# A change to a kernel

A Trainium2 kernel in Tile for eight cores. Each change is traced through the code before it is run; then its result is given, and at the end why.

## The inputs

From the reference program:

~~~python
D_MODEL = 1024
BATCH = 1
SEQ = 512
DEPTH = 2
HEAD_DIM = 64
N_HEADS = D_MODEL // HEAD_DIM
N_SB_HEADS = N_HEADS // 2
N_DIL_HEADS = N_HEADS - N_SB_HEADS
N_FOX_HEADS = N_HEADS
D_ATTN = N_HEADS * HEAD_DIM
D_FF = -(-8 * D_MODEL // (3 * 256)) * 256
ROPE_THETA = 500000.0
ROT_DIM = HEAD_DIM // 4
Q_BLOCK = 128
DIL_PATTERNS = ((128, 1), (512, 4), (2048, 16))
RMS_EPS = 1e-5
N_EVEN = (DEPTH + 1) // 2
N_ODD = DEPTH // 2
kernel_name = "hybrid_stickbreak_dilated_fox_trunk"
_drawn_inputs = setup_float32
def setup_float32(seed: int = 0) -> dict:
    key = jax.random.key(0)
    ks = jax.random.split(key, 12)
    f32 = jnp.float32
    res_scale = (2.0 * DEPTH) ** -0.5
    x = jax.random.normal(ks[0], (BATCH, SEQ, D_MODEL), f32)
    norm_mix = 1.0 + 0.02 * jax.random.normal(ks[1], (DEPTH, D_MODEL), f32)
    w_qkv_even = jax.random.normal(ks[2], (N_EVEN, D_MODEL, 3 * D_ATTN), f32) * D_MODEL ** -0.5
    w_o_even = jax.random.normal(ks[3], (N_EVEN, D_ATTN, D_MODEL), f32) * (D_ATTN ** -0.5 * res_scale)
    w_qkvf_odd = jax.random.normal(ks[4], (N_ODD, D_MODEL, 3 * D_ATTN + N_FOX_HEADS), f32) * D_MODEL ** -0.5
    b_forget = jax.random.uniform(ks[5], (N_ODD, N_FOX_HEADS), f32, minval=1.0, maxval=4.0)
    w_o_odd = jax.random.normal(ks[6], (N_ODD, D_ATTN, D_MODEL), f32) * (D_ATTN ** -0.5 * res_scale)
    norm_ffn = 1.0 + 0.02 * jax.random.normal(ks[7], (DEPTH, D_MODEL), f32)
    w_ffn_in = jax.random.normal(ks[8], (DEPTH, D_MODEL, 2 * D_FF), f32) * D_MODEL ** -0.5
    w_ffn_out = jax.random.normal(ks[9], (DEPTH, D_FF, D_MODEL), f32) * (D_FF ** -0.5 * res_scale)
    norm_final = 1.0 + 0.02 * jax.random.normal(ks[10], (D_MODEL,), f32)
    return {"x": x, "norm_mix": norm_mix, "w_qkv_even": w_qkv_even, "w_o_even": w_o_even,
            "w_qkvf_odd": w_qkvf_odd, "b_forget": b_forget, "w_o_odd": w_o_odd,
            "norm_ffn": norm_ffn, "w_ffn_in": w_ffn_in, "w_ffn_out": w_ffn_out,
            "norm_final": norm_final}
def setup_float32(seed=0):
    import zlib
    import numpy as np
    out = dict(_drawn_inputs(seed))
    spreads = {}
    factors = {'norm_mix': 6.966, 'norm_ffn': 4.958, 'norm_final': 2.922}
    for name, (base, spread) in spreads.items():
        noise = np.random.default_rng([zlib.crc32(name.encode()), seed]).standard_normal(out[name].shape)
        drawn = base * np.exp(spread * noise) if base else spread * noise
        out[name] = __import__('jax').numpy.asarray(drawn.astype(out[name].dtype))
    for name, factor in factors.items():
        out[name] = (out[name] * factor).astype(out[name].dtype)
    return out
def setup_inputs():
    return {k: jnp.asarray(v).astype(jnp.bfloat16) for k, v in setup_float32(0).items()}
~~~

## The kernel

This version passes the check below.

~~~python
import math
import numpy as np
import concourse.bass as bass
from concourse import mybir
from concourse.kernels.custom_comms.mesh import tile_mesh_allgather_device
G = [list(range(8))]
F16 = mybir.dt.float16
BF16 = mybir.dt.bfloat16
F32 = mybir.dt.float32
ACT = mybir.ActivationFunctionType
ALU = mybir.AluOpType
AX = mybir.AxisListType
NEG = -1.0e30
SEQ = 512
EPS = 1e-5
CORES = ("core_a", "core_b", "hbm")
def input_shard_spec():
    return {
        "w_o_even": (None, None, CORES),
        "w_o_odd": (None, None, CORES),
        "w_ffn_out": (None, None, CORES),
        "norm_final": (CORES,),
        "norm_ffn": (None, CORES),
    }
def _bf16(a):
    import ml_dtypes
    return np.asarray(a, np.float32).astype(ml_dtypes.bfloat16)
def _constants():
    p = np.arange(128)[:, None]
    c128 = np.arange(128)[None, :]
    c512 = np.arange(512)[None, :]
    c16 = {}
    c16["ident"] = (p == c128) * 1.0
    c16["nident"] = (p == c128) * -1.0
    c16["nstri"] = (p > c128) * -1.0
    c16["nones"] = np.full((128, 128), -1.0)
    c16["ftri"] = (p <= c512) * 1.0
    sel = np.zeros((128, 256))
    for r in range(4):
        sel[r, (r // 2) * 128:(r // 2) * 128 + 128] = 1.0
        sel[32 + r, (r // 2) * 128:(r // 2) * 128 + 128] = 1.0
    c16["sel"] = sel
    perm = np.zeros((128, 32))
    for d in range(8):
        perm[64 + d + 8, d] = -1.0
        perm[64 + d, d + 8] = 1.0
    c16["perm"] = perm
    inv = 500000.0 ** (-np.arange(8, dtype=np.float32) * 2.0 / 16)
    ang = np.arange(512, dtype=np.float32)[None, :] * inv[:, None].astype(np.float32)
    cos = np.ones((128, 512))
    sin = np.zeros((128, 512))
    cos[64:72] = np.cos(ang)
    cos[72:80] = np.cos(ang)
    sin[64:72] = np.sin(ang)
    sin[72:80] = np.sin(ang)
    c16["cos"] = cos
    c16["sin"] = sin
    cb = {}
    delta = 384 + p - c512
    cnt = (delta >= 0) * ((delta <= 128) * 1 + (delta % 4 == 0) * 1 + (delta % 16 == 0) * 1)
    t = np.where(cnt > 0, np.log(np.maximum(cnt, 1)), NEG)
    hi = np.asarray(_bf16(t), np.float32)
    cb["mdi"] = hi
    cb["mdilo"] = np.where(cnt > 0, t - hi, 0.0)
    cb["msb"] = np.where(c128 > p, 0.0, NEG)
    cb["mfi"] = np.where(c128 <= p, 0.0, NEG)
    return c16, cb
def kernel(tc, ins, outs):
    nc = tc.nc
    PE, DVE, SC, GP, SP = nc.tensor, nc.vector, nc.scalar, nc.gpsimd, nc.sync
    pid = SP.partition_id()
    def after(ld, ins_):
        tc.add_manual_dep(
            ld.ins, ins_.ins.name,
            mybir.DependencyInfo(mybir.DependencyClass.Sync, mybir.DependencyReason.DATA),
            reason="load issue order",
        )
    def mm(out, lhsT, rhs, start, stop, **k):
        return PE.matmul(out, lhsT, rhs, start=start, stop=stop, skip_group_check=True, **k)
    with tc.sbuf_pool(name="const", bufs=1) as cp, tc.sbuf_pool(name="w", bufs=1) as wp, \
            tc.sbuf_pool(name="act", bufs=1) as ap, tc.sbuf_pool(name="tmp", bufs=3) as tp, \
            tc.psum_pool(name="ps", bufs=8) as pp:
        def bank(dt=F32):
            return pp.tile([128, 512 if dt == F32 else 1024], dt, name="bank", tag="bank")
        def preload(name, prev):
            i = SC.preload_act_table_set(name)
            if prev is not None:
                after(i, prev)
            return i
        c16, cb = _constants()
        identb = cp.tile([128, 128], BF16, name="identb")
        SC.dma_start(out=identb[:], in_=nc.inline_tensor(_bf16(np.eye(128)), name="cid")[:, :])
        xr = ap.tile([128, 4, 1024], BF16, name="xr")
        xs = ins["x"][0].rearrange("(t p) d -> p t d", p=128)
        for t in range(4):
            [SP, SC][t % 2].dma_start(out=xr[:, t], in_=xs[:, t])
        gcol = cp.tile([128, 8], BF16, name="gcol")
        gnx = cp.tile([128, 4], BF16, name="gnx")
        with nc.allow_non_contiguous_dma("tiny"):
            SC.dma_start(out=gcol[:], in_=ins["norm_mix"][0].rearrange("(k p) -> p k", p=128))
        gcol32 = cp.tile([128, 8], F32, name="gcol32")
        GP.tensor_copy(gcol32[:], gcol[:])
        wqkv0 = wp.tile([128, 8, 3, 2, 64], BF16, name="wqkv0")
        src = ins["w_qkv_even"][0].rearrange("(k p) f -> p k f", p=128)
        for t in range(3):
            for g in range(2):
                SP.dma_start(out=wqkv0[:, :, t, g], in_=src[:, :, bass.ds(pid * 64 + t * 1024 + g * 512, 64)])
        n16 = sum(v.shape[1] for v in c16.values())
        nb = sum(v.shape[1] for v in cb.values())
        a16 = nc.inline_tensor(np.concatenate(list(c16.values()), 1).astype(np.float16), name="ca16")
        ab = nc.inline_tensor(_bf16(np.concatenate(list(cb.values()), 1)), name="cab")
        t16 = cp.tile([128, n16], F16, name="t16")
        tb_ = cp.tile([128, nb], BF16, name="tb_")
        SP.dma_start(out=tb_[:], in_=ab[:, :])
        SP.dma_start(out=t16[:], in_=a16[:, :])
        preload("natural_log_exp_and_others", None)
        C = {}
        for tl, d in ((t16, c16), (tb_, cb)):
            o = 0
            for n, v in d.items():
                C[n] = tl[:, o:o + v.shape[1]]
                o += v.shape[1]
        xo = ap.tile([128, 4, 128], BF16, name="xo")
        SP.dma_start(out=xo[:], in_=xs[:, :, bass.ds(pid * 128, 128)])
        with nc.allow_non_contiguous_dma("tiny"):
            SP.dma_start(out=gnx[:, 0:2], in_=ins["norm_ffn"].rearrange("l p -> p l"))
            SP.dma_start(out=gnx[:, 2:3], in_=ins["norm_mix"][1:2, bass.ds(pid * 128, 128)].rearrange("l p -> p l"))
        gn = cp.tile([128, 4], F32, name="gn")
        GP.tensor_copy(gn[:, 0:3], gnx[:, 0:3])
        ident32 = cp.tile([128, 128], F32, name="ident32")
        GP.tensor_scalar(ident32[:], identb[:], 1.0, None, ALU.mult)
        nident32 = cp.tile([128, 128], F32, name="nident32")
        GP.tensor_scalar(nident32[:], identb[:], -1.0, None, ALU.mult)
        ones32 = cp.tile([128, 128], F32, name="ones32")
        GP.memset(ones32[:], 1.0)
        onesb = cp.tile([128, 1], BF16, name="onesb")
        GP.memset(onesb[:], 1.0)
        epst = cp.tile([128, 1], F32, name="epst")
        GP.memset(epst[:], EPS)
        onet = cp.tile([128, 1], F32, name="onet")
        GP.memset(onet[:], 1.0)
        r12 = cp.tile([128, SEQ], BF16, name="r12")
        GP.memset(r12[:], 0.0)
        def ld_(gate, **k):
            ld = SP.dma_start(**k)
            if gate is not None:
                after(ld, gate)
        def load_o(l, gate):
            w = wp.tile([128, 8, 128], BF16, name="wo%d" % l)
            if l == 0:
                s = ins["w_o_even"][0].rearrange("(a r p) f -> a p r f", a=2, p=64)
                for a in range(2):
                    ld_(gate, out=w[a * 64:(a + 1) * 64], in_=s[a])
            else:
                ld_(gate, out=w[:], in_=ins["w_o_odd"][0].rearrange("(r p) f -> p r f", p=128))
            return w
        def load_in(l, gate):
            w = wp.tile([128, 8, 2, 352], BF16, name="win%d" % l)
            s = ins["w_ffn_in"][l].rearrange("(k p) f -> p k f", p=128)
            for a in range(2):
                for h in range(2):
                    ld_(gate, out=w[:, 4 * h:4 * h + 4, a], in_=s[:, 4 * h:4 * h + 4, bass.ds(pid * 352 + a * 2816, 352)])
            return w
        def load_out(l, gate):
            w = wp.tile([128, 8, 3, 128], BF16, name="wout%d" % l)
            s = ins["w_ffn_out"][l].rearrange("(r f) d -> f r d", r=8)
            for m in range(3):
                nr = 128 if m < 2 else 96
                ld_(gate, out=w[0:nr, :, m], in_=s[m * 128:m * 128 + nr])
            return w
        wo0 = load_o(0, None)
        win0 = load_in(0, None)
        wout0 = load_out(0, None)
        def allgather(dst, srct, stream=None, pat="R p f -> S p R f"):
            tile_mesh_allgather_device(tc, dst, srct, pat, replica_groups=G, stream=stream)
        HALF = (slice(0, 256), slice(256, 512))
        ssx = tp.tile([128, 4], F32, name="ssx", bufs=1)
        for t in range(4):
            jk = tp.tile([128, 1024], BF16, name="jk", tag="jk", bufs=1)
            SC.activation(jk[:], xr[:, t], ACT.Square, accum_out=ssx[:, t:t + 1])
        xg = ap.tile([128, 8, SEQ], F16, name="xg")
        tps = [bank(BF16) for _ in range(4)]
        for t in range(4):
            for k in range(8):
                PE.transpose(tps[k // 2][:, (k % 2) * 512 + t * 128:(k % 2) * 512 + (t + 1) * 128],
                             xr[:, t, k * 128:(k + 1) * 128], identb[:])
        for k in range(8):
            v = tps[k // 2][:, (k % 2) * 512:(k % 2) * 512 + 512]
            DVE.tensor_scalar(xg[:, k], v, gcol32[:, k:k + 1], None, ALU.mult)
        rcol0 = tp.tile([128, 4], F32, name="rcol0", bufs=1)
        SC.activation(rcol0[:], ssx[:], ACT.Ln, bias=epst[:], scale=1.0 / 1024)
        last = SC.activation(rcol0[:], rcol0[:], ACT.Exp, scale=-0.5)
        preload("softplus", last)
        psq, psk = bank(), bank()
        for k in range(8):
            mm(psq[:], wqkv0[:, k, 0].rearrange("p g c -> p (g c)"), xg[:, k], k == 0, k == 7)
        for k in range(8):
            mm(psk[:], wqkv0[:, k, 1].rearrange("p g c -> p (g c)"), xg[:, k], k == 0, k == 7)
        psr = bank()
        for t in range(4):
            dg = tp.tile([128, 128], F32, name="dg32", tag="dg32", bufs=4)
            DVE.tensor_scalar(dg[:], ident32[:], rcol0[:, t:t + 1], None, ALU.mult)
            mm(psr[:, t * 128:(t + 1) * 128], ones32[:], dg[:], True, True)
        rstd0 = ap.tile([128, SEQ], F32, name="rstd0")
        DVE.tensor_copy(rstd0[:], psr[:])
        psv = bank()
        for t in range(4):
            for k in range(8):
                mm(psv[:, t * 128:(t + 1) * 128], xg[:, k, t * 128:(t + 1) * 128],
                   wqkv0[:, k, 2].rearrange("p g c -> p (g c)"), k == 0, k == 7)
        q16 = ap.tile([128, SEQ], F16, name="q16")
        k16 = ap.tile([128, SEQ], F16, name="k16")
        DVE.scalar_tensor_tensor(q16[:], psq[:], 0.125, rstd0[:], ALU.mult, ALU.mult)
        DVE.tensor_tensor(k16[:], psk[:], rstd0[:], ALU.mult)
        vt = ap.tile([128, 4, 128], F16, name="vt")
        SBG = {"a": [(1, 128, 0, 128), (0, 0, 128, 256)],
               "b": [(3, 384, 0, 128), (2, 256, 128, 256)],
               "c": [(1, 256, 0, 256), (0, 256, 256, 256)]}
        l16, m16 = {}, {}
        for gname, blks in SBG.items():
            z = bank()
            w = sum(b_[3] for b_ in blks)
            for jb, i0, c, n in blks:
                diag = i0 == jb * 128
                mm(z[:, c:c + n], k16[0:64, jb * 128:(jb + 1) * 128], q16[0:64, i0:i0 + n], True, not diag)
                if diag:
                    mm(z[:, c:c + 128], C["ident"], C["msb"], False, True)
            for d, sgn, e in ((l16, 1.0, GP), (m16, -1.0, DVE)):
                t32 = ap.tile([128, 512], F32, name="sp32" + gname, tag="sp32", bufs=4)
                last = SC.activation(t32[:, 0:w], z[:, 0:w], ACT.Softplus, scale=sgn)
                d[gname] = ap.tile([128, w], F16, name="sp16%s%d" % (gname, sgn > 0))
                e.tensor_scalar(d[gname][:], t32[:, 0:w], 60000.0, None, ALU.min)
        preload("natural_log_exp_and_others", last)
        for x_ in (q16, k16):
            ps = bank()
            mm(ps[64:96, :], C["perm"][64:96, :], x_[64:96, :], True, True)
            t2 = tp.tile([128, SEQ], F16, name="rt2", tag="rt2", bufs=2)
            GP.tensor_tensor(t2[64:96, :], x_[64:96, :], C["cos"][64:96, :], ALU.mult)
            t1 = tp.tile([128, SEQ], F16, name="rt1", tag="rt1", bufs=2)
            DVE.tensor_tensor(t1[64:96, :], ps[64:96, :], C["sin"][64:96, :], ALU.mult)
            DVE.tensor_tensor(x_[64:96, :], t1[64:96, :], t2[64:96, :], ALU.add)
        for t in range(4):
            SC.activation(vt[:, t], psv[:, t * 128:(t + 1) * 128], ACT.Copy, scale=rcol0[:, t:t + 1])
        def sm_scores(zi, o, hs, ib, qt, kt, bias):
            n = 128 * (ib + 1)
            mm(zi[:, o:o + n], qt[hs, ib * 128:(ib + 1) * 128], kt[hs, 0:n], True, False)
            bias(zi[:, o:o + n], n, ib)
        def sm_exp(zi, o, ib):
            n = 128 * (ib + 1)
            nm = tp.tile([128, 1], F32, name="nm", tag="nm", bufs=8)
            DVE.tensor_reduce(nm[:], zi[:, o:o + n], AX.X, ALU.max, negate=True)
            p = tp.tile([128, SEQ], F16, name="p", tag="p", bufs=6)
            l = tp.tile([128, 1], F32, name="l", tag="l", bufs=8)
            SC.activation(p[:, 0:n], zi[:, o:o + n], ACT.Exp, bias=nm[:], accum_out=l[:])
            rl = tp.tile([128, 1], F32, name="rl", tag="rl", bufs=8)
            DVE.reciprocal(rl[:], l[:])
            dg = tp.tile([128, 128], F16, name="dg", tag="dg", bufs=6)
            DVE.tensor_scalar(dg[:], C["ident"], rl[:], None, ALU.mult)
            return p, dg
        def sm_transpose(pt, o, pd, ib):
            p, dg = pd
            for jb in range(ib + 1):
                mm(pt[:, o + jb * 128:o + (jb + 1) * 128], p[:, jb * 128:(jb + 1) * 128], dg[:], True, True)
        def sm_pv(po, hs, ib, vt_, cols, pts, o):
            oc = (ib % 2) * 128
            for jb in range(ib + 1):
                mm(po[hs, oc:oc + 128], vt_[:, jb, cols], pts[:, o + jb * 128:o + (jb + 1) * 128], jb == 0, jb == ib)
        def evac(eng, dst, src_):
            if eng is SC:
                return SC.activation(dst, src_, ACT.Copy)
            return eng.tensor_copy(dst, src_)
        def dil_bias(zi, n, ib):
            mm(zi, C["ident"], C["mdi"][:, 384 - 128 * ib:512], False, False)
            mm(zi, C["ident"], C["mdilo"][:, 384 - 128 * ib:512], False, True)
        def o_gather(hf, oT, l):
            oall = ap.tile([128, 8, 256], F16, name="oall%d%d" % (l, hf), tag="oall%d" % hf)
            allgather(oall[:], oT[:], stream="o%d" % hf)
            return oall
        def sb_acc(gname):
            blks = SBG[gname]
            w = sum(b_[3] for b_ in blks)
            z = bank()
            mm(z[:, 0:w], C["nident"], m16[gname][:], True, False)
            todo = []
            for jb, i0, c, n in blks:
                for g2, blks2 in SBG.items():
                    if (g2 == "a") != (gname == "a"):
                        continue
                    for j2, d0, c2, n2 in blks2:
                        if j2 > jb:
                            todo.append((c + d0 - i0, n2, g2, c2))
            for c, n, g2, c2 in todo:
                mm(z[:, c:c + n], C["nones"], l16[g2][:, c2:c2 + n], False, False)
            mm(z[:, 0:w], C["nstri"], l16[gname][:], False, True)
            return z
        def sb_exp(gname, z):
            w = sum(b_[3] for b_ in SBG[gname])
            t = ap.tile([128, w], F16, name="aT" + gname)
            SC.activation(t[:], z[:, 0:w], ACT.Exp)
            return t
        def sb_pv(po, hf, aT):
            blks = sorted((b_[0], b_[1], b_[2], b_[3], g) for g in aT for b_ in SBG[g])
            for i, (jb, i0, c, n, g) in enumerate(blks):
                mm(po[0:64, i0 - 256 * hf:i0 - 256 * hf + n], vt[:, jb, 0:64], aT[g][:, c:c + n], i == 0, i == len(blks) - 1)
        hd = slice(64, 128)
        za = sb_acc("a")
        zi01, zi2, zi3 = bank(), bank(), bank()
        sm_scores(zi01, 0, hd, 0, q16, k16, dil_bias)
        sm_scores(zi01, 128, hd, 1, q16, k16, dil_bias)
        aTa = sb_exp("a", za)
        p0 = sm_exp(zi01, 0, 0)
        p1 = sm_exp(zi01, 128, 1)
        zb, zc = sb_acc("b"), sb_acc("c")
        sm_scores(zi2, 0, hd, 2, q16, k16, dil_bias)
        sm_scores(zi3, 0, hd, 3, q16, k16, dil_bias)
        poA = bank()
        pt = bank()
        sm_transpose(pt, 0, p0, 0)
        sm_transpose(pt, 128, p1, 1)
        sb_pv(poA, 0, {"a": aTa})
        p2 = sm_exp(zi2, 0, 2)
        pts = tp.tile([128, SEQ], F16, name="pts", tag="pts", bufs=4)
        evac(DVE, pts[:, 0:384], pt[:, 0:384])
        sm_pv(poA, hd, 0, vt, hd, pts, 0)
        sm_pv(poA, hd, 1, vt, hd, pts, 128)
        aT = {"b": sb_exp("b", zb)}
        p3 = sm_exp(zi3, 0, 3)
        oT = ap.tile([128, 256], F16, name="oT00", tag="oT", bufs=2)
        DVE.tensor_copy(oT[:], poA[:, 0:256])
        oalls = [o_gather(0, oT, 0)]
        aT["c"] = sb_exp("c", zc)
        pt2, pt3 = bank(), bank()
        sm_transpose(pt2, 0, p2, 2)
        pts2 = tp.tile([128, SEQ], F16, name="pts", tag="pts", bufs=4)
        evac(DVE, pts2[:, 0:384], pt2[:, 0:384])
        sm_transpose(pt3, 0, p3, 3)
        pts3 = tp.tile([128, SEQ], F16, name="pts", tag="pts", bufs=4)
        evac(DVE, pts3[:], pt3[:])
        poB = bank()
        sb_pv(poB, 1, aT)
        sm_pv(poB, hd, 2, vt, hd, pts2, 0)
        sm_pv(poB, hd, 3, vt, hd, pts3, 0)
        oT = ap.tile([128, 256], F16, name="oT01", tag="oT", bufs=2)
        DVE.tensor_copy(oT[:], poB[:, 0:256])
        oalls.append(o_gather(1, oT, 0))
        def residual(ps, hf, g, name):
            x16 = ap.tile([128, 256], F16, name="x16" + name, tag="x16", bufs=2)
            i = DVE.tensor_scalar(x16[:], ps[:, 0:256], g, None, ALU.mult)
            sq = tp.tile([128, 256], BF16, name="sq", tag="sq", bufs=2)
            SC.activation(sq[:], ps[:, 0:256], ACT.Square)
            xall = ap.tile([128, 8, 256], F16, name="xall" + name, tag="xall%d" % hf)
            allgather(xall[:], x16[:], stream="x%d" % hf)
            pss = bank()
            mm(pss[0:1, 0:256], onesb[:, 0:1], sq[:], True, True)
            srow = tp.tile([1, 256], F32, name="srow", tag="srow", bufs=2)
            SC.activation(srow[:], pss[0:1, 0:256], ACT.Copy)
            s8 = ap.tile([8, 256], F32, name="s8" + name, tag="s8%d" % hf)
            allgather(s8[:], srow[:], stream="s%d" % hf, pat="R p f -> S (R p) f")
            xn = ap.tile([128, 256], F32, name="xn" + name, tag="xn%d" % hf, bufs=2)
            DVE.tensor_copy(xn[:], ps[:, 0:256])
            return xall, s8, xn, i
        rstd_last = [None]
        def rstd_of(s8, name, hf):
            ps = bank()
            mm(ps[:, 0:256], ones32[0:8, :], s8[:], True, True)
            for t in range(2):
                mm(ps[:, 256 + t:257 + t], s8[:, t * 128:(t + 1) * 128], ones32[0:8, 0:1], True, True)
            ln = tp.tile([128, 258], F32, name="ln", tag="ln", bufs=2)
            SC.activation(ln[:], ps[:, 0:258], ACT.Ln, bias=epst[:], scale=1.0 / 1024)
            r = ap.tile([128, 258], F32, name="rs" + name, tag="rs%d" % hf)
            rstd_last[0] = SC.activation(r[:], ln[:], ACT.Exp, scale=-0.5)
            return r
        def o_proj(oall, w, hf, add, g, name):
            ps = bank()
            add(ps, hf)
            for r in range(8):
                mm(ps[:, 0:256], w[:, r], oall[:, r], False, r == 7)
            return residual(ps, hf, g, name)
        def ffn_in(l, xs_, win):
            acts = {}
            rs = {}
            for hf in (0, 1):
                rs[hf] = rstd_of(xs_[hf][1], "f%d%d" % (l, hf), hf)
            preload("silu_and_others", rstd_last[0])
            for hf in (0, 1):
                xall, s8 = xs_[hf][0:2]
                for m in range(3):
                    nr = 128 if m < 2 else 96
                    pg = bank()
                    for a in range(2):
                        for k in range(8):
                            mm(pg[0:nr, a * 256:a * 256 + 256], win[:, k, a, m * 128:m * 128 + nr], xall[:, k], k == 0, k == 7)
                    r = rs[hf][0:nr, 0:256]
                    gg = tp.tile([128, 256], F32, name="gg", tag="gg", bufs=3)
                    DVE.tensor_tensor(gg[0:nr], pg[0:nr, 0:256], r, ALU.mult)
                    sg = tp.tile([128, 256], F32, name="sg", tag="sg", bufs=3)
                    last = SC.activation(sg[0:nr], gg[0:nr], ACT.Silu)
                    sr = tp.tile([128, 256], F32, name="sr", tag="sr", bufs=3)
                    DVE.tensor_tensor(sr[0:nr], sg[0:nr], r, ALU.mult)
                    at = tp.tile([128, 256], F16, name="at", tag="at", bufs=3)
                    DVE.tensor_tensor(at[0:nr], pg[0:nr, 256:512], sr[0:nr], ALU.mult)
                    aall = ap.tile([128, 8, 256], F16, name="aall%d%d" % (m, hf), tag="aall%d%d" % (m, hf))
                    allgather(aall[0:nr], at[0:nr], stream="a%d%d" % (m, hf))
                    acts[m, hf] = aall
            preload("natural_log_exp_and_others", last)
            return acts
        def addx(xs_):
            def f(ps, hf):
                mm(ps[:, 0:256], ident32[:], xs_[hf][2][:], True, False)
            return f
        def addx0(ps, hf):
            for t in range(2):
                mm(ps[:, t * 128:(t + 1) * 128], xo[:, 2 * hf + t], identb[:], t == 0, False)
        X = [o_proj(oalls[hf], wo0, hf, addx0, gn[:, 0:1], "a0%d" % hf) for hf in (0, 1)]
        acts = ffn_in(0, X, win0)
        X2 = []
        for hf in (0, 1):
            ps = bank()
            addx(X)(ps, hf)
            for m in range(3):
                nr = 128 if m < 2 else 96
                for r in range(8):
                    mm(ps[:, 0:256], wout0[0:nr, r, m], acts[m, hf][0:nr, r], False, m == 2 and r == 7)
            X2.append(residual(ps, hf, gn[:, 2:3], "f0%d" % hf))
        X_ = X2
        gate = X[1][3]
        wqkv1 = wp.tile([128, 8, 3, 128], BF16, name="wqkv1")
        wvf = wp.tile([128, 8, 130], BF16, name="wvf")
        s = ins["w_qkvf_odd"][0].rearrange("(k p) f -> p k f", p=128)
        ld_(gate, out=wvf[:, :, 0:128], in_=s[:, :, bass.ds(pid * 128 + 2048, 128)])
        bft = cp.tile([128, 2], BF16, name="bft")
        with nc.allow_non_contiguous_dma("tiny"):
            ld_(gate, out=wvf[:, :, 128:130], in_=s[:, :, bass.ds(pid * 2 + 3072, 2)])
            ld_(gate, out=bft[:], in_=ins["b_forget"][0:1, bass.ds(pid * 2, 2)].partition_broadcast(128))
        for t in range(2):
            ld_(gate, out=wqkv1[:, :, t], in_=s[:, :, bass.ds(pid * 128 + t * 1024, 128)])
        wo1 = load_o(1, gate)
        q1 = ap.tile([128, SEQ], F16, name="q1")
        k1 = ap.tile([128, SEQ], F16, name="k1")
        v1 = ap.tile([128, 4, 128], F16, name="v1")
        lf16 = tp.tile([128, 4, 2, 2], F16, name="lf16", bufs=1)
        lfr = lf16[:].rearrange("p t h e -> p t (h e)")
        oalls = []
        def fox_bias(h):
            def f(zi, n, ib):
                mm(zi[:, 0:n], C["sel"][:, h * 128:(h + 1) * 128], r12[:, 0:n], False, False)
                mm(zi[:, n - 128:n], C["ident"], C["mfi"], False, True)
            return f
        for hf in (0, 1):
            xall, s8 = X_[hf][0:2]
            hs_ = HALF[hf]
            psv = bank()
            for t in range(2):
                for k in range(8):
                    mm(psv[:, t * 130:t * 130 + 130], xall[:, k, t * 128:(t + 1) * 128], wvf[:, k], k == 0, k == 7)
            rs = rstd_of(s8, "m1%d" % hf, hf)
            rc = rs[:, 256:258]
            psq = bank()
            for a in range(2):
                for k in range(8):
                    mm(psq[:, a * 256:a * 256 + 256], wqkv1[:, k, a], xall[:, k], k == 0, k == 7)
            pv = psv[:, 0:260].rearrange("p (t c) -> p t c", t=2)
            fl = tp.tile([128, 2, 2], F32, name="fl", tag="fl", bufs=2)
            DVE.tensor_tensor(fl[:], pv[:, :, 128:130], rc.unsqueeze(2).to_broadcast([128, 2, 2]), ALU.mult)
            DVE.tensor_tensor(fl[:], fl[:], bft[:].unsqueeze(1).to_broadcast([128, 2, 2]), ALU.add)
            fn = tp.tile([128, 4], F32, name="fn", tag="fn", bufs=2)
            flf = fl[:].rearrange("p a b -> p (a b)")
            DVE.scalar_tensor_tensor(fn[:], flf, -1.0, flf, ALU.mult, ALU.min)
            SC.activation(fn[:], fn[:], ACT.Exp)
            SC.activation(fn[:], fn[:], ACT.Ln, bias=onet[:])
            lf = tp.tile([128, 4], F32, name="lf", tag="lf", bufs=2)
            DVE.scalar_tensor_tensor(lf[:], flf, 0.0, fn[:], ALU.min, ALU.subtract)
            lfv = lf[:].rearrange("p (t h) -> p t h", h=2)
            ts = slice(2 * hf, 2 * hf + 2)
            DVE.tensor_copy(lf16[:, ts, :, 0], lfv)
            DVE.tensor_tensor(lf16[:, ts, :, 1], lfv, lf16[:, ts, :, 0], ALU.subtract)
            pfr = bank()
            t0 = 2 * hf
            mm(pfr[0:4, 0:256], lfr[:, t0], C["ftri"][:, 0:256], True, False)
            for t in range(t0):
                mm(pfr[0:4, 0:256], lfr[:, t], C["ftri"][:, 128:384], False, False)
            mm(pfr[0:4, 128:256], lfr[:, t0 + 1], C["ftri"][:, 0:128], False, True)
            DVE.tensor_scalar(r12[0:4, hs_], pfr[0:4, 0:256], -1.0, None, ALU.mult)
            DVE.scalar_tensor_tensor(r12[32:36, hs_], pfr[0:4, 0:256], -1.0, r12[0:4, hs_], ALU.mult, ALU.subtract)
            DVE.scalar_tensor_tensor(q1[:, hs_], psq[:, 0:256], 0.125, rs[:, 0:256], ALU.mult, ALU.mult)
            DVE.tensor_tensor(k1[:, hs_], psq[:, 256:512], rs[:, 0:256], ALU.mult)
            for t in range(2):
                SC.activation(v1[:, 2 * hf + t], pv[:, t, 0:128], ACT.Copy, scale=rc[:, t:t + 1])
            po = bank()
            H = [slice(0, 64), slice(64, 128)]
            ibs = (2 * hf, 2 * hf + 1)
            off = {0: 0, 1: 128, 2: 0, 3: 0}
            zz, pp_, pt_ = {}, {}, {}
            for h in range(2):
                for ib in ibs:
                    if off[ib] == 0:
                        zcur = bank()
                    zz[h, ib] = zcur
                    sm_scores(zcur, off[ib], H[h], ib, q1, k1, fox_bias(h))
            for ib in ibs:
                for h in range(2):
                    pp_[h, ib] = sm_exp(zz[h, ib], off[ib], ib)
            for ib in ibs:
                for h in range(2):
                    if off[ib] == 0:
                        pt_[h] = (bank(), tp.tile([128, SEQ], F16, name="pts", tag="pts", bufs=4))
                    ptb, pts = pt_[h]
                    sm_transpose(ptb, off[ib], pp_[h, ib], ib)
                    sl = slice(off[ib], off[ib] + 128 * (ib + 1))
                    evac([DVE, SC][h], pts[:, sl], ptb[:, sl])
                    sm_pv(po, H[h], ib, v1, H[h], pts, off[ib])
            oT = ap.tile([128, 256], F16, name="oT1%d" % hf, tag="oT", bufs=2)
            DVE.tensor_copy(oT[:], po[:, 0:256])
            oalls.append(o_gather(hf, oT, 1))
            if hf == 0:
                gate = X2[1][3]
                win1 = load_in(1, gate)
                wout1 = load_out(1, gate)
                gfb = cp.tile([128, 128], BF16, name="gfb")
                ld_(gate, out=gfb[:], in_=ins["norm_final"][:].unsqueeze(0).partition_broadcast(128))
        X3 = [o_proj(oalls[hf], wo1, hf, addx(X2), gn[:, 1:2], "a1%d" % hf) for hf in (0, 1)]
        acts = ffn_in(1, X3, win1)
        for hf in (0, 1):
            pst = [bank(), bank()]
            for t in range(2):
                mm(pst[t][:, 0:128], X3[hf][2][:, t * 128:(t + 1) * 128], ident32[:], True, False)
            for ms in ((0, 1), (2,)):
                for t in range(2):
                    for m in ms:
                        nr = 128 if m < 2 else 96
                        for r in range(8):
                            mm(pst[t][:, 0:128], acts[m, hf][0:nr, r, t * 128:(t + 1) * 128], wout1[0:nr, r, m],
                               False, m == 2 and r == 7)
            payi = ap.tile([128, 130], mybir.dt.int32, name="pay%d" % hf)
            pay = payi[:, 0:128].bitcast(F16)
            pss = tp.tile([128, 2], F32, name="pss", tag="pss", bufs=2)
            for t in range(2):
                jk = tp.tile([128, 128], F32, name="jk2", tag="jk2", bufs=2)
                SC.activation(jk[:], pst[t][:, 0:128], ACT.Square, accum_out=pss[:, t:t + 1])
                DVE.tensor_tensor(pay[:, t * 128:(t + 1) * 128], pst[t][:, 0:128], gfb[:], ALU.mult)
            DVE.tensor_copy(payi[:, 128:130].bitcast(F32), pss[:])
            fin = ap.tile([128, 8, 130], mybir.dt.int32, name="fin%d" % hf)
            allgather(fin[:], payi[:], stream="fin%d" % hf)
            ss = tp.tile([128, 2], F32, name="ss", tag="ss", bufs=2)
            DVE.tensor_reduce(ss[:], fin[:, :, 128:130].bitcast(F32).rearrange("p r t -> p t r"), AX.X, ALU.add)
            SC.activation(ss[:], ss[:], ACT.Ln, bias=epst[:], scale=1.0 / 1024)
            SC.activation(ss[:], ss[:], ACT.Exp, scale=-0.5)
            for t in range(2):
                y = ap.tile([128, 8, 128], BF16, name="y%d%d" % (hf, t))
                DVE.tensor_scalar(y[:], fin[:, :, t * 64:(t + 1) * 64].bitcast(F16), ss[:, t:t + 1], None, ALU.mult)
                r0 = (2 * hf + t) * 128
                [SP, SC][t % 2].dma_start(out=outs[0][0][r0:r0 + 128, :], in_=y[:].rearrange("p r d -> p (r d)"))
~~~

## The check

Each version is built for the chip and then run in the instruction-level simulator with its race detector on. The run must end, and the outputs must be finite and agree with the reference within bounds. A version can fail by a data race, a semaphore race, a deadlock, NaN or inf, wrong values, a read of memory that it has not written, or a refusal by the build. The simulator fills memory that was never written with NaN and refuses most reads of bytes that still belong to an earlier tile. Tile gives a tile its slot at its first write; tiles of one tag take their slots in the order in which the code first writes them, while other ready work may be reordered; a deadlock over slots is found when the kernel is built. The race detector takes semaphore waits and drains, with what follows from them, as order. Queue order serves between TensorE's matmuls and transposes, except in the row-tile case below; on another engine it does not order a compute instruction's write after an earlier compute instruction's read, whatever the distance. It also counts as data races, when nothing orders them, two engines on one PSUM bank and 32-partition quadrant, reads included; two matmuls from different row tiles of one tiling mode into one bank and quadrant; and two Pool instructions in which different Q7 cores both read or both write the same 16 partitions, the cores being counted from each operand's start partition. A wait on an engine's compute instruction covers its earlier compute instructions. Most reads of SBUF or PSUM bytes last written under another tensor's name are refused, padding included.

## Change 1, to the kernel above

~~~diff
--- before.py
+++ after.py
@@ -34,11 +34,11 @@
     c16["nident"] = (p == c128) * -1.0
     c16["nstri"] = (p > c128) * -1.0
     c16["nones"] = np.full((128, 128), -1.0)
-    c16["ftri"] = (p <= c512) * 1.0
+    c16["ftri"] = (p <= c512[:, :256]) * 1.0
     sel = np.zeros((128, 256))
-    for r in range(4):
-        sel[r, (r // 2) * 128:(r // 2) * 128 + 128] = 1.0
-        sel[32 + r, (r // 2) * 128:(r // 2) * 128 + 128] = 1.0
+    for r in range(2):
+        sel[r, r * 128:r * 128 + 128] = 1.0
+        sel[32 + r, r * 128:r * 128 + 128] = 1.0
     c16["sel"] = sel
     perm = np.zeros((128, 32))
     for d in range(8):
@@ -89,15 +89,15 @@
             return i
         c16, cb = _constants()
         identb = cp.tile([128, 128], BF16, name="identb")
+        gcol = cp.tile([128, 8], BF16, name="gcol")
+        with nc.allow_non_contiguous_dma("tiny"):
+            SC.dma_start(out=gcol[:], in_=ins["norm_mix"][0].rearrange("(k p) -> p k", p=128))
         SC.dma_start(out=identb[:], in_=nc.inline_tensor(_bf16(np.eye(128)), name="cid")[:, :])
         xr = ap.tile([128, 4, 1024], BF16, name="xr")
         xs = ins["x"][0].rearrange("(t p) d -> p t d", p=128)
         for t in range(4):
             [SP, SC][t % 2].dma_start(out=xr[:, t], in_=xs[:, t])
-        gcol = cp.tile([128, 8], BF16, name="gcol")
         gnx = cp.tile([128, 4], BF16, name="gnx")
-        with nc.allow_non_contiguous_dma("tiny"):
-            SC.dma_start(out=gcol[:], in_=ins["norm_mix"][0].rearrange("(k p) -> p k", p=128))
         gcol32 = cp.tile([128, 8], F32, name="gcol32")
         GP.tensor_copy(gcol32[:], gcol[:])
         wqkv0 = wp.tile([128, 8, 3, 2, 64], BF16, name="wqkv0")
@@ -190,17 +190,23 @@
         rcol0 = tp.tile([128, 4], F32, name="rcol0", bufs=1)
         SC.activation(rcol0[:], ssx[:], ACT.Ln, bias=epst[:], scale=1.0 / 1024)
         last = SC.activation(rcol0[:], rcol0[:], ACT.Exp, scale=-0.5)
+        dgs = []
+        psq, psk = bank(), bank()
+        def qk0(ks):
+            for k in ks:
+                mm(psq[:], wqkv0[:, k, 0].rearrange("p g c -> p (g c)"), xg[:, k], k == 0, k == 7)
+                mm(psk[:], wqkv0[:, k, 1].rearrange("p g c -> p (g c)"), xg[:, k], k == 0, k == 7)
+        qk0(range(6))
+        psr = bank()
+        for t in range(4):
+            dg = tp.tile([128, 128], F32, name="dg32", tag="dg32", bufs=4)
+            last = SC.activation(dg[:], ident32[:], ACT.Copy, scale=rcol0[:, t:t + 1])
+            dgs.append(dg)
         preload("softplus", last)
-        psq, psk = bank(), bank()
-        for k in range(8):
-            mm(psq[:], wqkv0[:, k, 0].rearrange("p g c -> p (g c)"), xg[:, k], k == 0, k == 7)
-        for k in range(8):
-            mm(psk[:], wqkv0[:, k, 1].rearrange("p g c -> p (g c)"), xg[:, k], k == 0, k == 7)
-        psr = bank()
-        for t in range(4):
-            dg = tp.tile([128, 128], F32, name="dg32", tag="dg32", bufs=4)
-            DVE.tensor_scalar(dg[:], ident32[:], rcol0[:, t:t + 1], None, ALU.mult)
+        for t in range(4):
+            dg = dgs[t]
             mm(psr[:, t * 128:(t + 1) * 128], ones32[:], dg[:], True, True)
+        qk0((6, 7))
         rstd0 = ap.tile([128, SEQ], F32, name="rstd0")
         DVE.tensor_copy(rstd0[:], psr[:])
         psv = bank()
@@ -217,7 +223,13 @@
                "b": [(3, 384, 0, 128), (2, 256, 128, 256)],
                "c": [(1, 256, 0, 256), (0, 256, 256, 256)]}
         l16, m16 = {}, {}
+        perms = []
         for gname, blks in SBG.items():
+            if gname == "b":
+                for x_ in (q16, k16):
+                    ps = bank()
+                    mm(ps[64:96, :], C["perm"][64:96, :], x_[64:96, :], True, True)
+                    perms.append(ps)
             z = bank()
             w = sum(b_[3] for b_ in blks)
             for jb, i0, c, n in blks:
@@ -225,22 +237,20 @@
                 mm(z[:, c:c + n], k16[0:64, jb * 128:(jb + 1) * 128], q16[0:64, i0:i0 + n], True, not diag)
                 if diag:
                     mm(z[:, c:c + 128], C["ident"], C["msb"], False, True)
-            for d, sgn, e in ((l16, 1.0, GP), (m16, -1.0, DVE)):
+            for d, sgn, e in ((l16, 1.0, DVE), (m16, -1.0, DVE)):
                 t32 = ap.tile([128, 512], F32, name="sp32" + gname, tag="sp32", bufs=4)
                 last = SC.activation(t32[:, 0:w], z[:, 0:w], ACT.Softplus, scale=sgn)
                 d[gname] = ap.tile([128, w], F16, name="sp16%s%d" % (gname, sgn > 0))
                 e.tensor_scalar(d[gname][:], t32[:, 0:w], 60000.0, None, ALU.min)
         preload("natural_log_exp_and_others", last)
-        for x_ in (q16, k16):
-            ps = bank()
-            mm(ps[64:96, :], C["perm"][64:96, :], x_[64:96, :], True, True)
+        for x_, ps in zip((q16, k16), perms):
             t2 = tp.tile([128, SEQ], F16, name="rt2", tag="rt2", bufs=2)
             GP.tensor_tensor(t2[64:96, :], x_[64:96, :], C["cos"][64:96, :], ALU.mult)
             t1 = tp.tile([128, SEQ], F16, name="rt1", tag="rt1", bufs=2)
             DVE.tensor_tensor(t1[64:96, :], ps[64:96, :], C["sin"][64:96, :], ALU.mult)
             DVE.tensor_tensor(x_[64:96, :], t1[64:96, :], t2[64:96, :], ALU.add)
         for t in range(4):
-            SC.activation(vt[:, t], psv[:, t * 128:(t + 1) * 128], ACT.Copy, scale=rcol0[:, t:t + 1])
+            after(SC.activation(vt[:, t], psv[:, t * 128:(t + 1) * 128], ACT.Copy, scale=rcol0[:, t:t + 1]), last)
         def sm_scores(zi, o, hs, ib, qt, kt, bias):
             n = 128 * (ib + 1)
             mm(zi[:, o:o + n], qt[hs, ib * 128:(ib + 1) * 128], kt[hs, 0:n], True, False)
@@ -310,36 +320,36 @@
         aTa = sb_exp("a", za)
         p0 = sm_exp(zi01, 0, 0)
         p1 = sm_exp(zi01, 128, 1)
-        zb, zc = sb_acc("b"), sb_acc("c")
-        sm_scores(zi2, 0, hd, 2, q16, k16, dil_bias)
-        sm_scores(zi3, 0, hd, 3, q16, k16, dil_bias)
-        poA = bank()
-        pt = bank()
+        poA, pt = bank(), bank()
+        zb = sb_acc("b")
+        sb_pv(poA, 0, {"a": aTa})
         sm_transpose(pt, 0, p0, 0)
         sm_transpose(pt, 128, p1, 1)
-        sb_pv(poA, 0, {"a": aTa})
-        p2 = sm_exp(zi2, 0, 2)
         pts = tp.tile([128, SEQ], F16, name="pts", tag="pts", bufs=4)
         evac(DVE, pts[:, 0:384], pt[:, 0:384])
+        sm_scores(zi3, 0, hd, 3, q16, k16, dil_bias)
         sm_pv(poA, hd, 0, vt, hd, pts, 0)
         sm_pv(poA, hd, 1, vt, hd, pts, 128)
-        aT = {"b": sb_exp("b", zb)}
-        p3 = sm_exp(zi3, 0, 3)
         oT = ap.tile([128, 256], F16, name="oT00", tag="oT", bufs=2)
         DVE.tensor_copy(oT[:], poA[:, 0:256])
         oalls = [o_gather(0, oT, 0)]
+        p3 = sm_exp(zi3, 0, 3)
+        zc = sb_acc("c")
+        aT = {"b": sb_exp("b", zb)}
+        sm_scores(zi2, 0, hd, 2, q16, k16, dil_bias)
         aT["c"] = sb_exp("c", zc)
+        p2 = sm_exp(zi2, 0, 2)
         pt2, pt3 = bank(), bank()
-        sm_transpose(pt2, 0, p2, 2)
-        pts2 = tp.tile([128, SEQ], F16, name="pts", tag="pts", bufs=4)
-        evac(DVE, pts2[:, 0:384], pt2[:, 0:384])
         sm_transpose(pt3, 0, p3, 3)
         pts3 = tp.tile([128, SEQ], F16, name="pts", tag="pts", bufs=4)
         evac(DVE, pts3[:], pt3[:])
         poB = bank()
         sb_pv(poB, 1, aT)
+        sm_transpose(pt2, 0, p2, 2)
+        pts2 = tp.tile([128, SEQ], F16, name="pts", tag="pts", bufs=4)
+        evac(DVE, pts2[:, 0:384], pt2[:, 0:384])
+        sm_pv(poB, hd, 3, vt, hd, pts3, 0)
         sm_pv(poB, hd, 2, vt, hd, pts2, 0)
-        sm_pv(poB, hd, 3, vt, hd, pts3, 0)
         oT = ap.tile([128, 256], F16, name="oT01", tag="oT", bufs=2)
         DVE.tensor_copy(oT[:], poB[:, 0:256])
         oalls.append(o_gather(1, oT, 0))
@@ -360,6 +370,7 @@
             DVE.tensor_copy(xn[:], ps[:, 0:256])
             return xall, s8, xn, i
         rstd_last = [None]
+        gates = {}
         def rstd_of(s8, name, hf):
             ps = bank()
             mm(ps[:, 0:256], ones32[0:8, :], s8[:], True, True)
@@ -380,16 +391,17 @@
             acts = {}
             rs = {}
             for hf in (0, 1):
-                rs[hf] = rstd_of(xs_[hf][1], "f%d%d" % (l, hf), hf)
-            preload("silu_and_others", rstd_last[0])
-            for hf in (0, 1):
-                xall, s8 = xs_[hf][0:2]
+                xall = xs_[hf][0]
                 for m in range(3):
                     nr = 128 if m < 2 else 96
                     pg = bank()
                     for a in range(2):
                         for k in range(8):
                             mm(pg[0:nr, a * 256:a * 256 + 256], win[:, k, a, m * 128:m * 128 + nr], xall[:, k], k == 0, k == 7)
+                    if m == 0 and hf == 0:
+                        for h2 in (0, 1):
+                            rs[h2] = rstd_of(xs_[h2][1], "f%d%d" % (l, h2), h2)
+                        preload("silu_and_others", rstd_last[0])
                     r = rs[hf][0:nr, 0:256]
                     gg = tp.tile([128, 256], F32, name="gg", tag="gg", bufs=3)
                     DVE.tensor_tensor(gg[0:nr], pg[0:nr, 0:256], r, ALU.mult)
@@ -397,8 +409,8 @@
                     last = SC.activation(sg[0:nr], gg[0:nr], ACT.Silu)
                     sr = tp.tile([128, 256], F32, name="sr", tag="sr", bufs=3)
                     DVE.tensor_tensor(sr[0:nr], sg[0:nr], r, ALU.mult)
-                    at = tp.tile([128, 256], F16, name="at", tag="at", bufs=3)
-                    DVE.tensor_tensor(at[0:nr], pg[0:nr, 256:512], sr[0:nr], ALU.mult)
+                    at = tp.tile([128, 256], F16, name="at", tag="at", bufs=6)
+                    gates[l, m, hf] = DVE.tensor_tensor(at[0:nr], pg[0:nr, 256:512], sr[0:nr], ALU.mult)
                     aall = ap.tile([128, 8, 256], F16, name="aall%d%d" % (m, hf), tag="aall%d%d" % (m, hf))
                     allgather(aall[0:nr], at[0:nr], stream="a%d%d" % (m, hf))
                     acts[m, hf] = aall
@@ -423,23 +435,24 @@
                     mm(ps[:, 0:256], wout0[0:nr, r, m], acts[m, hf][0:nr, r], False, m == 2 and r == 7)
             X2.append(residual(ps, hf, gn[:, 2:3], "f0%d" % hf))
         X_ = X2
-        gate = X[1][3]
         wqkv1 = wp.tile([128, 8, 3, 128], BF16, name="wqkv1")
         wvf = wp.tile([128, 8, 130], BF16, name="wvf")
         s = ins["w_qkvf_odd"][0].rearrange("(k p) f -> p k f", p=128)
+        gate = gates[0, 0, 0]
         ld_(gate, out=wvf[:, :, 0:128], in_=s[:, :, bass.ds(pid * 128 + 2048, 128)])
         bft = cp.tile([128, 2], BF16, name="bft")
         with nc.allow_non_contiguous_dma("tiny"):
             ld_(gate, out=wvf[:, :, 128:130], in_=s[:, :, bass.ds(pid * 2 + 3072, 2)])
             ld_(gate, out=bft[:], in_=ins["b_forget"][0:1, bass.ds(pid * 2, 2)].partition_broadcast(128))
         for t in range(2):
-            ld_(gate, out=wqkv1[:, :, t], in_=s[:, :, bass.ds(pid * 128 + t * 1024, 128)])
-        wo1 = load_o(1, gate)
+            ld_(gates[0, 1 + t, 0], out=wqkv1[:, :, t], in_=s[:, :, bass.ds(pid * 128 + t * 1024, 128)])
+        wo1 = load_o(1, gates[0, 2, 0])
         q1 = ap.tile([128, SEQ], F16, name="q1")
         k1 = ap.tile([128, SEQ], F16, name="k1")
         v1 = ap.tile([128, 4, 128], F16, name="v1")
-        lf16 = tp.tile([128, 4, 2, 2], F16, name="lf16", bufs=1)
-        lfr = lf16[:].rearrange("p t h e -> p t (h e)")
+        ftri32 = cp.tile([128, 256], F32, name="ftri32")
+        GP.tensor_copy(ftri32[:], C["ftri"])
+        ftot = cp.tile([2, 1], F32, name="ftot")
         oalls = []
         def fox_bias(h):
             def f(zi, n, ib):
@@ -461,27 +474,25 @@
                     mm(psq[:, a * 256:a * 256 + 256], wqkv1[:, k, a], xall[:, k], k == 0, k == 7)
             pv = psv[:, 0:260].rearrange("p (t c) -> p t c", t=2)
             fl = tp.tile([128, 2, 2], F32, name="fl", tag="fl", bufs=2)
-            DVE.tensor_tensor(fl[:], pv[:, :, 128:130], rc.unsqueeze(2).to_broadcast([128, 2, 2]), ALU.mult)
-            DVE.tensor_tensor(fl[:], fl[:], bft[:].unsqueeze(1).to_broadcast([128, 2, 2]), ALU.add)
+            for t in range(2):
+                gate = DVE.scalar_tensor_tensor(fl[:, t], pv[:, t, 128:130], rc[:, t:t + 1], bft[:], ALU.mult, ALU.add)
             fn = tp.tile([128, 4], F32, name="fn", tag="fn", bufs=2)
             flf = fl[:].rearrange("p a b -> p (a b)")
             DVE.scalar_tensor_tensor(fn[:], flf, -1.0, flf, ALU.mult, ALU.min)
             SC.activation(fn[:], fn[:], ACT.Exp)
             SC.activation(fn[:], fn[:], ACT.Ln, bias=onet[:])
-            lf = tp.tile([128, 4], F32, name="lf", tag="lf", bufs=2)
-            DVE.scalar_tensor_tensor(lf[:], flf, 0.0, fn[:], ALU.min, ALU.subtract)
-            lfv = lf[:].rearrange("p (t h) -> p t h", h=2)
-            ts = slice(2 * hf, 2 * hf + 2)
-            DVE.tensor_copy(lf16[:, ts, :, 0], lfv)
-            DVE.tensor_tensor(lf16[:, ts, :, 1], lfv, lf16[:, ts, :, 0], ALU.subtract)
+            lf = tp.tile([128, 2, 2], F32, name="lf", tag="lf", bufs=2)
+            DVE.scalar_tensor_tensor(lf[:].rearrange("p a b -> p (a b)"), flf, 0.0, fn[:], ALU.min, ALU.subtract)
             pfr = bank()
-            t0 = 2 * hf
-            mm(pfr[0:4, 0:256], lfr[:, t0], C["ftri"][:, 0:256], True, False)
-            for t in range(t0):
-                mm(pfr[0:4, 0:256], lfr[:, t], C["ftri"][:, 128:384], False, False)
-            mm(pfr[0:4, 128:256], lfr[:, t0 + 1], C["ftri"][:, 0:128], False, True)
-            DVE.tensor_scalar(r12[0:4, hs_], pfr[0:4, 0:256], -1.0, None, ALU.mult)
-            DVE.scalar_tensor_tensor(r12[32:36, hs_], pfr[0:4, 0:256], -1.0, r12[0:4, hs_], ALU.mult, ALU.subtract)
+            mm(pfr[0:2, 0:256], lf[:, 0], ftri32[:], True, False)
+            mm(pfr[0:2, 128:256], lf[:, 1], ftri32[:, 0:128], False, True)
+            off_ = 0.0 if hf == 0 else ftot[:]
+            DVE.tensor_scalar(r12[0:2, hs_], pfr[0:2, 0:256], off_, -1.0, ALU.add, ALU.mult)
+            nf = tp.tile([2, 256], F32, name="nf", tag="nf", bufs=2)
+            SC.activation(nf[:], pfr[0:2, 0:256], ACT.Identity, bias=off_)
+            DVE.scalar_tensor_tensor(r12[32:34, hs_], nf[:], -1.0, r12[0:2, hs_], ALU.mult, ALU.subtract)
+            if hf == 0:
+                GP.tensor_copy(ftot[:], nf[:, 255:256])
             DVE.scalar_tensor_tensor(q1[:, hs_], psq[:, 0:256], 0.125, rs[:, 0:256], ALU.mult, ALU.mult)
             DVE.tensor_tensor(k1[:, hs_], psq[:, 256:512], rs[:, 0:256], ALU.mult)
             for t in range(2):
@@ -512,8 +523,7 @@
             oT = ap.tile([128, 256], F16, name="oT1%d" % hf, tag="oT", bufs=2)
             DVE.tensor_copy(oT[:], po[:, 0:256])
             oalls.append(o_gather(hf, oT, 1))
-            if hf == 0:
-                gate = X2[1][3]
+            if hf == 1:
                 win1 = load_in(1, gate)
                 wout1 = load_out(1, gate)
                 gfb = cp.tile([128, 128], BF16, name="gfb")
~~~

### Trace

1. The diff, in order.
 - `ftri` shrinks to 256 columns. `sel` keeps rows 0, 1, 32 and 33.
 - The `gcol` load moves up on SC.
 - `psq`/`psk` matmuls interleave, `psr` goes between k=5 and k=6, and the four `dg32` tiles are written by SC.
 - The perm matmuls move before block group "b". Both softplus clamps go to DVE. The `vt` copies get `after(..., last)`.
 - The layer-0 attention banks (`za, zi01, zb, poA, pt, zi3, zc, zi2, pt3, poB, pt2`) are written in a new order.
 - `rstd_of` moves inside `ffn_in`, after the first `pg`. `at` gets six slots, and `gates` gates the layer-1 loads.
 - The forget-gate prefix sum is rebuilt with fp32 `lf`, `ftri32`, `ftot` and `nf`. `win1`/`wout1`/`gfb` load at hf 1.

2. Constants. Offsets in `C` come from `v.shape[1]`, so a narrower `ftri` shifts later slices consistently. The remaining reader is `GP.tensor_copy(ftri32[:], C["ftri"])`, [128,256] on both sides. `n16` uses the same shapes. Nothing reads columns past 255.

3. Opening banks, eight slots. `tps` takes 4, then `psq, psk, psr, psv` make 8 by first write. Does any first write need a slot freed only by later code? z "a" needs a `tps` bank, freed by the `xg` evacuation earlier in the code. After it come the q perm, the k perm, z "b" and z "c", reusing the other `tps` banks, `psq`, `psk` or `psr`, all read before. `psv` stays until `vt`, which waits for the last Softplus, and that needs only z "a", "b", "c". No cycle. `start` on `psr` clears bits only in its own bank, so the open psq and psk sums survive; k=0 starts and k=7 stops each.

4. `dg32`: four tiles, four slots, all written by `SC.activation(..., ACT.Copy, scale=rcol0[:, t:t + 1])`, a legal [128,1] fp32 pointer. `ident32` is written by GP before. The value is ident times rcol0, as the matmul by `ones32` needs. The softplus preload follows the last copy; the Ln and Exp sit before it through rcol0.

5. Perm matmuls read `q16[64:96]` and `k16[64:96]` before DVE rotates them. Is the unrotated value still there? The rotate `DVE.tensor_tensor(x_[64:96, :], t1..., t2...)` takes t1, which reads `ps`, so it cannot come before the matmul. The "b" and "c" score matmuls read rows 0:64 only. Each perm has its own bank, so no other row tile shares it. Closed by data.

6. Clamps: DVE reads fp32 `t32` and writes fp16, legal. `sp32` has four slots for six tiles; the fifth waits for the first clamp, which needs only the first Softplus.

7. Layer-0 attention. First writes in order: za, zi01, zb, poA, pt, zi3, zc, zi2, then pt3, poB, pt2. The first eight can fill the pool. pt3 then needs a release: za is read by `aTa`, written earlier; zi01 by p0 and p1; pt by its evacuation. All precede pt3 in the code, so serial execution in code order always finds a slot. `bank()` calls for zi2 and zi3 take no slot until written.
 `poB`: `sb_pv` writes partitions 0–63, its first block (0,256) spanning all 256 columns with start. `sm_pv` for ib=3 fills columns 128–255 of partitions 64–127, completes jb=0..3, then ib=2 starts in columns 0–127. Does that start destroy ib=3? The Trainium skill on PSUM says the flag clears bits, not data, and ib=3 is complete by then. `sm_pv` operands: pts3 and pts2 are matched to ib 3 and 2. Correct.

8. `ffn_in`: at hf=0, m=0 the pg matmuls come first, then both `rstd_of` calls, so `rs[0]` and `rs[1]` exist before `r = rs[hf]`. Both s8 gathers were emitted in `X` beforehand. The Silu preload waits for the second Exp. Keys (0,0,0), (0,1,0), (0,2,0) are set before use in the layer-1 loads; `1 + t` gives 1 and 2. Gates are DVE instructions that need no layer-1 weight, so no load waits on itself.

9. `fl`: in0 is PSUM [128,2], scalar `rc[:, t:t+1]` fp32, in1 `bft` [128,2]. One PSUM tensor input, so the limit holds. The result is (logit times rstd) plus bias, the former value.

10. Prefix sum. `mm(pfr[0:2, 0:256], lf[:, 0], ftri32[:], True, False)`: column c below 128 sums p≤c; columns 128–255 hold the whole tile 0. The second adds tile 1's prefix into 128–255, whose bits are set. At hf=0, nf column 255 is the 256-token total, copied to `ftot` by GP from SBUF. At hf=1 `off_ = ftot[:]` adds it; hi is `(pfr + off) * -1` in bf16, lo is `-nf - hi`. Rows 0,1 and 32,33 match the new `sel`: head h uses h and 32+h. Other rows of r12 were zeroed by the memset. `ftot` is first read at hf=1, written at hf=0 under that name.

11. Engine rules there. DVE's lo step has SBUF inputs nf and r12, both starting at partition 0, one quadrant, so the Trainium skill's hang condition for Vector inputs does not arise. Does DVE's read of pfr collide with ScalarE's Identity read of pfr? Both are on one bank and quadrant, and reads collide by the Trainium skill's PSUM page. Both access the same tile, and Tile serializes two engines on one bank within a tensor. Identity with a [2,1] fp32 bias is a legal ACTIVATE.

12. Pool. New full-width `ftri32` copy uses core 4 on partitions 64–79, while `GP.tensor_tensor(t2[64:96...])` uses core 0 there. Do they touch the same bytes? One reads ftri and writes ftri32; the other reads x_, cos and writes t2. No byte is shared, and no result passes between them. If the detector goes by partitions alone, a wait would have to separate them; the printed lines show none of Tile's semaphores, so a small risk remains. `ftot` starts at partition 0, as `nf` does.

13. Late loads: `gate` at hf=1 is the last fl instruction; win1, wout1 and gfb are used only after. Removed names `lf16`, `lfr`, `ts`, `t0` have no remaining reader. Space growth is about 1 KiB ftri32, 1.5 KiB at, 2 KiB nf and small padding, against a smaller t16.

14. Weighing: the bank order, the arithmetic and the gates close. The riskiest new access is the ScalarE read of `pfr` beside DVE's, closed by the same-tile serialization; the Pool partition question of step 12 is the residual doubt. The forecast is a pass.

Verdict before the run: it passes the check (chance of passing: 80 in 100).

### Result

The version was refused by the build.

~~~text
ValueError: Not enough space for pool "tmp" with 40.6875 kb per partition, max_allocated=0 in MemoryType.SB. There was 37.21875 kb per partition left
Pool allocated at kernel.py:96
~~~

## Trying a fix

The message asks 40.6875 KiB (41,664 bytes) for pool "tmp", with 37.21875 KiB (38,112) left by the pools opened before it. Recounted from its tiles, padded to 32 bytes, `tmp` gains 1,536 bytes by `at` going from three to six slots and 2,048 by two slots of `nf`, and loses 32 with `lf16`. In `const`, `ftri32` and `ftot` add 1,056 against 512 saved in `t16`. Step 13 lists most of this growth but never totals it against the room. A repair has to free 3,552 bytes. `wqkv1` has three slices and only `t` 0 and 1 are loaded or read: 2,048. `nident32` is never read: 512. One slot of `nf`: 1,024. That is 3,584, and `at` keeps its six slots.

~~~diff
--- before.py
+++ after.py
@@ -130,6 +130,4 @@
         ident32 = cp.tile([128, 128], F32, name="ident32")
         GP.tensor_scalar(ident32[:], identb[:], 1.0, None, ALU.mult)
-        nident32 = cp.tile([128, 128], F32, name="nident32")
-        GP.tensor_scalar(nident32[:], identb[:], -1.0, None, ALU.mult)
         ones32 = cp.tile([128, 128], F32, name="ones32")
         GP.memset(ones32[:], 1.0)
@@ -436,5 +434,5 @@
             X2.append(residual(ps, hf, gn[:, 2:3], "f0%d" % hf))
         X_ = X2
-        wqkv1 = wp.tile([128, 8, 3, 128], BF16, name="wqkv1")
+        wqkv1 = wp.tile([128, 8, 2, 128], BF16, name="wqkv1")
         wvf = wp.tile([128, 8, 130], BF16, name="wvf")
         s = ins["w_qkvf_odd"][0].rearrange("(k p) f -> p k f", p=128)
@@ -489,5 +487,5 @@
             off_ = 0.0 if hf == 0 else ftot[:]
             DVE.tensor_scalar(r12[0:2, hs_], pfr[0:2, 0:256], off_, -1.0, ALU.add, ALU.mult)
-            nf = tp.tile([2, 256], F32, name="nf", tag="nf", bufs=2)
+            nf = tp.tile([2, 256], F32, name="nf", tag="nf", bufs=1)
             SC.activation(nf[:], pfr[0:2, 0:256], ACT.Identity, bias=off_)
             DVE.scalar_tensor_tensor(r12[32:34, hs_], nf[:], -1.0, r12[0:2, hs_], ALU.mult, ALU.subtract)
~~~

The pool now needs 40,640 bytes and 40,672 are left, so it fits with 32 to spare. The second `nf` waits for the low-part step and the `ftot` copy of the first half, both earlier in the code, so one slot cannot deadlock. The other two edits remove bytes that nothing reads. The remaining risk is a fault that the refusal hid, in the bank order, the Pool accesses or the new prefix sum. Chance of passing: 71 in 100.

The patched version passed the check.

The run confirms that the three savings make the pools fit and that no second fault lay behind the refusal for the check; the patched version was not run on a chip. The patch cures the fault and keeps six slots for `at`. It gives up the second slot of `nf`, so the second half's write waits for the first half's low-part step. No run tested one edit alone. `nf` could instead share the slots of `srow`.

## Why change 1 failed

The build's rule decides: a pool's padded tiles, each tag counted at its largest tile times `bufs`, must fit in what the earlier pools leave of a partition. The net growth is 4096 bytes, 3552 in "tmp" and 544 in "const". Undone in the message's figures, it leaves the kernel before the change 544 bytes of slack, and only that slack protected it.

On a chip. The build refuses this version, so no program exists and nothing reaches a chip.

The trace in hindsight. Step 13 stopped short: "Space growth is about 1 KiB ftri32, 1.5 KiB at, 2 KiB nf and small padding, against a smaller t16." The sizes in that sentence are right. The fault is that it assumed room without totalling the pools, although every shape is printed, and so the forecast of a pass in step 14 was wrong.

By those shapes "const" holds 11104 bytes, "w" 53280, "act" 110336 and "tmp" 41664. Together that is 216384 bytes, above the roughly 208 KiB (212992 bytes) that the Trainium skill's SBUF page gives as usable on trn2. A total this close to the limit had to be added in bytes.

Step 12 left a Pool partition doubt. The patched version keeps the Pool lines it names and passed the detector, so that doubt was no fault for the check. Step 14 named an access as the main risk and never weighed space.

To carry over. When a change adds tiles, enlarges them or raises `bufs` in a kernel whose SBUF pools nearly fill the partition, sum every pool in padded bytes against the usable limit: growth of 4096 bytes is fatal where 544 bytes are free.
